# A change to a kernel

A Trainium2 kernel in Tile for eight cores. Each change is traced through the code before it is run; then its result is given, and at the end why.

## The inputs

From the reference program:

~~~python
D_MODEL = 1024
BATCH = 1
SEQ = 256
DEPTH = 2
ATT_HEADS = 8
ATT_HEAD_DIM = 64
ATT_WIDTH = ATT_HEADS * ATT_HEAD_DIM
POOL_GROUPS = 4
POOL_GROUP_DIM = 64
POOL_WIDTH = POOL_GROUPS * POOL_GROUP_DIM
POOL_WINDOWS = (2, 4, 8, 16)
HGRN_HEADS = 4
HGRN_KEY_DIM = 64
HGRN_VAL_DIM = 64
HGRN_WIDTH = HGRN_HEADS * HGRN_KEY_DIM
MIX_WIDTH = ATT_WIDTH + POOL_WIDTH + HGRN_HEADS * HGRN_VAL_DIM
DILATED_GROUPS = ((128, 1), (512, 4), (2048, 16))
NUM_BUCKETS = 32
MAX_DISTANCE = 1024
HGRN_CHUNK = 64
D_FF = 2816
IN_SPLITS = (ATT_WIDTH, ATT_WIDTH, ATT_WIDTH, POOL_WIDTH,
             HGRN_WIDTH, HGRN_HEADS * HGRN_VAL_DIM, HGRN_WIDTH, HGRN_WIDTH,
             HGRN_HEADS * HGRN_VAL_DIM)
IN_COLS = sum(IN_SPLITS)
EPS = 1e-6
NEG = -1e30
kernel_name = "hybrid_dilated_pool_hgrn2_encoder"
_drawn_inputs = setup_float32
def setup_float32(seed: int = 0) -> dict:
    key = jax.random.key(0)
    ks = jax.random.split(key, 20)
    nrm = lambda k, shape, sc: jax.random.normal(k, shape, jnp.float32) * sc
    return {
        "x": nrm(ks[0], (BATCH, SEQ, D_MODEL), 1.0),
        "ffn1_norm": 1.0 + nrm(ks[1], (DEPTH, D_MODEL), 0.1),
        "ffn1_w_gate": nrm(ks[2], (DEPTH, D_MODEL, D_FF), D_MODEL ** -0.5),
        "ffn1_w_up": nrm(ks[3], (DEPTH, D_MODEL, D_FF), D_MODEL ** -0.5),
        "ffn1_w_down": nrm(ks[4], (DEPTH, D_FF, D_MODEL), D_FF ** -0.5),
        "mix_norm": 1.0 + nrm(ks[5], (DEPTH, D_MODEL), 0.1),
        "w_in": nrm(ks[6], (DEPTH, D_MODEL, IN_COLS), D_MODEL ** -0.5),
        "q_norm": 1.0 + nrm(ks[7], (DEPTH, ATT_HEADS, ATT_HEAD_DIM), 0.1),
        "k_norm": 1.0 + nrm(ks[8], (DEPTH, ATT_HEADS, ATT_HEAD_DIM), 0.1),
        "rel_bias": nrm(ks[9], (NUM_BUCKETS, ATT_HEADS), 0.5),
        "pool_w": nrm(ks[10], (DEPTH, POOL_GROUPS, POOL_GROUP_DIM, POOL_GROUP_DIM), POOL_GROUP_DIM ** -0.5),
        "pool_scale": 1.0 + nrm(ks[11], (DEPTH, POOL_WIDTH), 0.1),
        "hgrn_lb_logits": nrm(ks[12], (2, DEPTH, HGRN_WIDTH), 1.0),
        "hgrn_norm": 1.0 + nrm(ks[13], (DEPTH, HGRN_VAL_DIM), 0.1),
        "w_out": nrm(ks[14], (DEPTH, MIX_WIDTH, D_MODEL), MIX_WIDTH ** -0.5),
        "ffn2_norm": 1.0 + nrm(ks[15], (DEPTH, D_MODEL), 0.1),
        "ffn2_w_gate": nrm(ks[16], (DEPTH, D_MODEL, D_FF), D_MODEL ** -0.5),
        "ffn2_w_up": nrm(ks[17], (DEPTH, D_MODEL, D_FF), D_MODEL ** -0.5),
        "ffn2_w_down": nrm(ks[18], (DEPTH, D_FF, D_MODEL), D_FF ** -0.5),
    }
def setup_float32(seed=0):
    import zlib
    import numpy as np
    out = dict(_drawn_inputs(seed))
    spreads = {}
    factors = {'q_norm': 4.349, 'k_norm': 4.621}
    for name, (base, spread) in spreads.items():
        noise = np.random.default_rng([zlib.crc32(name.encode()), seed]).standard_normal(out[name].shape)
        drawn = base * np.exp(spread * noise) if base else spread * noise
        out[name] = __import__('jax').numpy.asarray(drawn.astype(out[name].dtype))
    for name, factor in factors.items():
        out[name] = (out[name] * factor).astype(out[name].dtype)
    return out
def setup_inputs():
    return {k: jnp.asarray(v).astype(jnp.bfloat16) for k, v in setup_float32(0).items()}
~~~

## The kernel

This version passes the check below. Parts that the changes do not touch are left out, as marked.

~~~python
import math
import ml_dtypes
import numpy as np
import concourse.bass as bass
from concourse import mybir
bf = mybir.dt.bfloat16
f32 = mybir.dt.float32
u8 = mybir.dt.uint8
ALU = mybir.AluOpType
AF = mybir.ActivationFunctionType
A3 = ("core_a", "core_b", "hbm")
G8 = [list(range(8))]
EPS = 1e-6
BF = ml_dtypes.bfloat16
EXPT = "natural_log_exp_and_others"
FFT = ((0, 128), (128, 128), (256, 96))
ZMIN = -10.0
CH = 32
SUB = 16
NCH = 256 // CH
def input_shard_spec():
    col = (None, None, A3)
# ... lines 23 to 36 left out
def _tables():
    rel = np.arange(512) - 255
    cnt = (np.abs(rel) <= 64).astype(int) + (rel % 4 == 0) + (rel % 16 == 0)
    oh = np.zeros((34, 512), np.float32)
    oh[_bucket(rel), np.arange(512)] = 1.0
    lc = np.where(cnt > 0, np.log(np.maximum(cnt, 1)), -1e30)
    oh[32] = lc.astype(BF).astype(np.float32)
    oh[33] = np.where(cnt > 0, lc - oh[32], 0.0)
    t = np.arange(256)
    pool = np.zeros((4, 256, 256), np.float32)
    for g, w in enumerate((2, 4, 8, 16)):
        lo = np.clip(t - w // 2, 0, 256)
        hi = np.clip(t + w - w // 2, 0, 256)
        pool[g] = ((t[:, None] >= lo) & (t[:, None] < hi)) / (hi - lo) - np.eye(256)
    i = np.arange(128)
    sub, blk, odd = i // SUB, i // CH, (i // SUB) % 2
    s, c = i[:, None], i[None]
    same = sub[:, None] == sub[None]
    cross = blk[:, None] == blk[None]
    m1f = (same & (s <= c) & (odd[None] == 0)) | (cross & (odd[None] == 1) & (odd[:, None] == 0))
    m1b = (same & (s >= c) & (odd[None] == 1)) | (cross & (odd[None] == 0) & (odd[:, None] == 1))
    m2f = (same & (s <= c))[:, odd == 1]
    m2b = (same & (s >= c))[:, odd == 0]
    msk = np.concatenate([m1f, m1b, m2f, m2b], 1).astype(np.uint8)
    cb = np.zeros((128, 128 + 128 // CH), np.float32)
    cb[:, 0:128] = (i[:, None] // 64 == i[None] // 64) / 64.0
    cb[:, 128:] = i[:, None] // CH == np.arange(128 // CH)[None]
    sg = np.stack([np.where(i < 64, 1.0, -1.0), np.where(i < 64, -1.0, 1.0)], 1).astype(np.float32)
    return oh.astype(BF), pool.reshape(1024, 256).astype(BF), msk, cb.astype(BF), sg
class K:
    def __init__(self, tc, ins, outs):
        self.tc, self.nc, self.ins, self.outs = tc, tc.nc, ins, outs
        self.n = self.xi = 0
        self.pend = []
        self.loads = []
    def tile(self, shape, dt, name):
        return self.cp.tile(shape, dt, name=name)
    def wt(self, shape, dt, tag, bufs=2):
        self.n += 1
        return self.wp.tile(shape, dt, name=f"{tag}_{self.n}", tag=tag, bufs=bufs)
    def bank(self, dt=f32, tag="b"):
        self.n += 1
        return self.ps.tile([128, 512 if dt == f32 else 1024], dt, name=f"{tag}{self.n}", tag=tag, bufs=2 if tag == "d" else 3)
    def dep(self, inst, prev, cls):
        self.tc.add_manual_dep(
            inst.ins, prev.ins.name, mybir.DependencyInfo(cls, mybir.DependencyReason.DATA), reason="order")
    def table(self, name):
        self.nc.scalar.preload_act_table_set(name)
    def load(self, n, gate=None):
        for _ in range(min(n, len(self.loads))):
            out, src = self.loads.pop(0)()
            d = self.nc.sync.dma_start(out=out, in_=src)
            if gate is not None:
                self.dep(d, gate, mybir.DependencyClass.Sync)
    def load_ffn(self, nm, l):
        ins = self.ins
        W = {}
        def alloc():
            W["g"] = self.wt([128, 8, 352], bf, "wg", 3)
            W["u"] = self.wt([128, 8, 352], bf, "wu", 3)
            W["d"] = self.wt([128, 3, 1024], bf, "wd", 3)
        def piece(key, k0):
            def go():
                if not W:
                    alloc()
                if key != "d":
                    src = ins[f"{nm}_w_{'gate' if key == 'g' else 'up'}"][l].rearrange("(k p) f -> p k f", p=128)
                    return W[key][:, k0:k0 + 2, :], src[:, k0:k0 + 2, :]
                w = FFT[k0][1]
                return W["d"][0:w, k0, :], ins[f"{nm}_w_down"][l][128 * k0:128 * k0 + w, :]
            return go
        self.loads += [piece("u", k) for k in (0, 2, 4, 6)] + [piece("g", k) for k in (0, 2, 4, 6)]
        self.loads += [piece("d", k) for k in range(3)]
        return W
    def load_mix(self, l):
        ins, pid, h2 = self.ins, self.pid, self.h2
        m = {}
        wi = m["wi"] = self.tile([128, 8, 512], bf, f"wi{l}")
        wo = m["wo"] = self.tile([128, 1024], bf, f"wo{l}")
        src = ins["w_in"][l].rearrange("(k p) f -> p k f", p=128)
        cols = [(128, 2304 + h2 * 64, 64), (192, 2560 + h2 * 64, 64),
                (320, 1024 + pid * 64, 64), (384, 2048 + pid * 32, 32), (416, 2048 + 32 + h2 * 128 - pid * 32, 32),
                (448, 1536 + pid * 32, 32), (480, 2816 + pid * 32, 32),
                (0, pid * 64, 64), (64, 512 + pid * 64, 64), (256, 1792 + h2 * 64, 64)]
        def piece(o, s, w):
            return lambda: (wi[:, :, o:o + w], src[:, :, bass.ds(s, w)])
        wsrc = ins["w_out"][l]
        self.loads.append(lambda: (wo[64:96, :], wsrc[bass.ds(768 + pid * 32, 32), :]))
        self.loads += [piece(*c) for c in cols]
        self.loads.append(lambda: (wo[0:64, :], wsrc[bass.ds(pid * 64, 64), :]))
        return m
    def consts(self):
        nc = self.nc
        self.table("silu_and_others")
        self.idb = self.tile([128, 128], bf, "idb")
        self.idf = self.tile([128, 128], f32, "idf")
        for t in (self.idb, self.idf):
            nc.gpsimd.memset(t[:], 0.0)
            nc.gpsimd.affine_select(out=t[:], in_=t[:], compare_op=ALU.not_equal, fill=1.0,
                                    base=0, pattern=[[-1, 128]], channel_multiplier=1)
        self.onesb = self.tile([128, 128], bf, "onesb")
        nc.vector.memset(self.onesb[:], 1.0)
        self.onesf = self.tile([128, 128], f32, "onesf")
        nc.vector.memset(self.onesf[:], 1.0)
        self.mhalf = self.tile([128, 1], f32, "mhalf")
        nc.vector.memset(self.mhalf[:], -0.5)
        self.o1024 = self.tile([128, 1], bf, "o1024")
        nc.vector.memset(self.o1024[:], 1.0 / 1024)
    def load_x(self):
        nc, ins, q = self.nc, self.ins, self.nc.sync
        x = ins["x"][0].rearrange("(a p) d -> p a d", p=128)
        self.xt = self.wt([128, 2, 1024], bf, "Dx", 1)
        self.gx = self.wt([128, 1024], bf, "S", 1)
        self.xo = self.tile([128, 2, 128], bf, "xo")
        q.dma_start(out=self.xt[:, 0, :], in_=x[:, 0, :])
        q.dma_start(out=self.gx[:], in_=ins["ffn1_norm"][0:1, :].to_broadcast([128, 1024]))
    def load_own(self):
        nc, ins, q = self.nc, self.ins, self.nc.sync
        x = ins["x"][0].rearrange("(a p) d -> p a d", p=128)
        q.dma_start(out=self.xt[:, 1, :], in_=x[:, 1, :])
        q.dma_start(out=self.xo[:], in_=x[:, :, bass.ds(self.pid * 128, 128)])
        self.gnb = self.tile([128, 6], bf, "gn")
        for i, nm in enumerate(("ffn1_norm", "mix_norm", "ffn2_norm")):
            q.dma_start(out=self.gnb[:, 2 * i:2 * i + 2],
                        in_=ins[nm].rearrange("l d -> d l")[bass.ds(self.pid * 128, 128), :])
    def x_src(self, a):
        nc = self.nc
        ss = self.wt([128, 1], f32, "ss")
        sq = self.wt([128, 1024], bf, "xsq", 1)
        nc.scalar.activation(sq[:], self.xt[:, a, :], AF.Square, scale=1.0 / 32, accum_out=ss[:])
        xg = self.wt([128, 1024], bf, "xg")
        nc.vector.tensor_tensor(out=xg[:], in0=self.xt[:, a, :], in1=self.gx[:], op=ALU.mult)
        nc.vector.tensor_scalar(out=ss[:], in0=ss[:], scalar1=EPS, scalar2=None, op0=ALU.add)
        st = self.stat_pre(ss)
        p = self.bank(bf)
        for k in range(8):
            nc.tensor.transpose(p[:, k * 128:k * 128 + 128], xg[:, k * 128:k * 128 + 128], self.idb[:])
        hT = self.wt([128, 1024], bf, "hT")
        nc.vector.tensor_copy(hT[:, 0:512], p[:, 0:512])
        nc.scalar.copy(hT[:, 512:1024], p[:, 512:1024])
        return (lambda k: hT[:, k * 128:k * 128 + 128]), st
    def own(self):
        nc = self.nc
        self.h = [None, None]
        self.gn = self.tile([128, 6], f32, "gnf")
        nc.vector.tensor_copy(self.gn[:], self.gnb[:])
        for a in range(2):
            po = self.bank(bf, "d")
            nc.tensor.transpose(po[:, 0:128], self.xo[:, a, :], self.idb[:])
            self.h[a] = self.wt([128, 128], f32, "h", 6)
            nc.vector.tensor_copy(self.h[a][:], po[:, 0:128])
    def load_consts(self):
        nc, ins, pid, h2, q = self.nc, self.ins, self.pid, self.h2, self.nc.sync
        oh, pool, msk, cb, sg = _tables()
        ohd = nc.inline_tensor(oh, name="ohtab")
        poold = nc.inline_tensor(pool, name="pooltab")
        mskd = nc.inline_tensor(msk, name="msktab")
        cbd = nc.inline_tensor(cb, name="cbtab")
        sgd = nc.inline_tensor(sg, name="sgtab")
        self.oh = self.wt([34, 512], bf, "o2", 1)
        self.rb = self.tile([32, 1], bf, "rb")
        self.msk = self.tile([128, 384], u8, "msk")
        self.cb = self.tile([128, 128 + 128 // CH], bf, "cb")
        self.bo, self.bmask = self.cb[:, 0:128], self.cb[:, 128:]
        self.sg = self.tile([128, 2], f32, "sg")
        self.pm = self.tile([128, 2, 256], bf, "pm")
        self.lg = self.tile([128, 2], bf, "lg")
        q.dma_start(out=self.oh[:], in_=ohd[:])
        q.dma_start(out=self.rb[:], in_=ins["rel_bias"][:, bass.ds(pid, 1)])
        q.dma_start(out=self.msk[:], in_=mskd[:])
        q.dma_start(out=self.cb[:], in_=cbd[:])
        q.dma_start(out=self.sg[:], in_=sgd[:])
        q.dma_start(out=self.pm[:], in_=poold[bass.ds(h2 * 256, 256), :].rearrange("(a p) t -> p a t", p=128))
        for d in range(2):
            q.dma_start(out=self.lg[64 * d:64 * d + 64, :],
                        in_=ins["hgrn_lb_logits"][d].rearrange("l c -> c l")[bass.ds(h2 * 64, 64), :])
    def load_small(self, l, m):
        ins, pid, h2, q = self.ins, self.pid, self.h2, self.nc.sync
        gb = m["gb"] = self.tile([128, 2], bf, f"gqk_b{l}")
        q.dma_start(out=gb[0:64, 0:1], in_=ins["q_norm"][l].rearrange("h d -> d h")[:, bass.ds(pid, 1)])
        q.dma_start(out=gb[64:128, 0:1], in_=ins["k_norm"][l].rearrange("h d -> d h")[:, bass.ds(pid, 1)])
        q.dma_start(out=gb[64:96, 1:2], in_=ins["hgrn_norm"][l].rearrange("(d o) -> d o", o=1)[bass.ds(pid % 2 * 32, 32), :])
        pw = m["pw"] = self.tile([32, 64], bf, f"pw{l}")
        q.dma_start(out=pw[:], in_=ins["pool_w"][l].rearrange("g c d -> (g c) d")[bass.ds(pid * 32, 32), :])
        psc = m["psc"] = self.tile([64, 1], bf, f"psc{l}")
        q.dma_start(out=psc[:], in_=ins["pool_scale"][l].rearrange("(d o) -> d o", o=1)[bass.ds(h2 * 64, 64), :])
        wop = m["wop"] = self.wt([64, 1024], bf, "wop", 1)
        q.dma_start(out=wop[:], in_=ins["w_out"][l][bass.ds(512 + h2 * 64, 64), :])
    def small_mix(self, m):
        nc = self.nc
        gb = m["gb"]
        g = m["gqk"] = self.wt([128, 2], f32, "gqk", 2)
        nc.vector.tensor_scalar(out=g[0:64, 0:1], in0=gb[0:64, 0:1], scalar1=0.125, scalar2=None, op0=ALU.mult)
        nc.vector.tensor_copy(g[64:128, 0:1], gb[64:128, 0:1])
        nc.vector.tensor_copy(g[64:96, 1:2], gb[64:96, 1:2])
        wo = m["wo"]
        nc.gpsimd.tensor_scalar(out=wo[64:96, :], in0=wo[64:96, :], scalar1=g[64:96, 1:2], scalar2=None, op0=ALU.mult)
        pscf = self.wt([64, 1], f32, "pscf")
        nc.vector.tensor_copy(pscf[:], m["psc"][:])
        pt = self.bank(bf, "d")
        nc.tensor.transpose(pt[0:64, 0:32], m["pw"][:], self.idb[0:32, 0:32])
        pwT = self.wt([64, 32], bf, "pwT")
        nc.vector.tensor_scalar(out=pwT[:], in0=pt[0:64, 0:32], scalar1=pscf[:], scalar2=None, op0=ALU.mult)
        for hh in range(2):
            pp = self.bank(tag="d")
            nc.tensor.matmul(pp[96:128, :], pwT[:], m["wop"][:, hh * 512:hh * 512 + 512], start=True, stop=True)
            nc.scalar.copy(m["wo"][96:128, hh * 512:hh * 512 + 512], pp[96:128, :])
    def bias_table(self):
        nc = self.nc
        tb = self.tile([34, 128], bf, "tb")
        nc.gpsimd.memset(tb[:], 1.0)
        rbf = self.tile([32, 1], f32, "rbf")
        nc.vector.tensor_copy(rbf[:], self.rb[:])
        nc.vector.tensor_scalar(out=tb[0:32, :], in0=tb[0:32, :], scalar1=rbf[:], scalar2=None, op0=ALU.mult)
        pb = self.bank(tag="d")
        nc.tensor.matmul(pb[:], tb[:], self.oh[:], start=True, stop=True)
        vb = self.wt([128, 512], f32, "xg", 2)
        nc.scalar.copy(vb[:], pb[:])
        dr = nc.dram_tensor("bias_scratch", [128 * 512], f32)
        nc.sync.dma_start(out=dr[:].rearrange("(p f) -> p f", p=128), in_=vb[:])
        self.T = self.tile([128, 384], f32, "Tbias")
        nc.sync.dma_start(out=self.T[:], in_=bass.AP(dr, 127, [[511, 128], [1, 384]]))
    def lower_bounds(self):
        nc = self.nc
        df = self.tile([128, 1], f32, "lbd")
        nc.vector.tensor_tensor(out=df[:], in0=self.lg[:, 0:1], in1=self.lg[:, 1:2], op=ALU.subtract)
        nc.vector.tensor_scalar(out=df[:], in0=df[:], scalar1=60.0, scalar2=None, op0=ALU.min)
        ex = self.tile([128, 1], f32, "lbe")
        nc.scalar.activation(ex[:], df[:], AF.Exp)
        nc.vector.tensor_scalar(out=ex[:], in0=ex[:], scalar1=1.0, scalar2=None, op0=ALU.add)
        lb1 = self.tile([128, 1], f32, "lb1")
        nc.vector.reciprocal(lb1[:], ex[:])
        om1 = self.tile([128, 1], f32, "om1")
        nc.vector.tensor_scalar(out=om1[:], in0=lb1[:], scalar1=-1.0, scalar2=1.0, op0=ALU.mult, op1=ALU.add)
        no1 = self.tile([128, 1], f32, "no1")
        nc.vector.tensor_scalar(out=no1[:], in0=om1[:], scalar1=-1.0, scalar2=None, op0=ALU.mult)
        self.lb = (lb1, om1, no1)
    def zero_tiles(self):
        nc = self.nc
        z = self.zt = {}
        self.ones = self.tile([128, 128], bf, "ones_scan")
        nc.gpsimd.memset(self.ones[:], 1.0)
        for nm, shp, dt in (("C", [128, 257], f32), ("qhf", [128, 256], bf), ("qhb", [128, 256], bf),
                            ("q2f", [128, 128], bf), ("q2b", [128, 128], bf), ("afb", [128, 2, 352], bf),
                            ("kh", [128, 256], bf), ("Ds", [128, NCH], f32), ("dE", [128, NCH, 3], f32)):
            z[nm] = self.tile(shp, dt, "z" + nm)
            nc.gpsimd.memset(z[nm][:], 0.0)
        z["vblk"] = self.tile([128, 2, 64, NCH // 2], bf, "zvblk")
    def stat_pre(self, ms, mix=False):
        nc = self.nc
        r = self.wt([128, 1], f32, "rcol", 4)
        nc.gpsimd.tensor_tensor(out=r[:], in0=ms[:], in1=self.mhalf[:], op=ALU.pow)
        dv = None
        if mix:
            dv = self.wt([128, 128], bf, "dv", 4)
            nc.vector.tensor_scalar(out=dv[:], in0=self.idf[:], scalar1=ms[:], scalar2=EPS, op0=ALU.mult, op1=ALU.mult)
        dg = self.wt([128, 128], f32, "diag")
        nc.vector.tensor_scalar(out=dg[:], in0=self.idf[:], scalar1=r[:], scalar2=None, op0=ALU.mult)
        return r, dg, dv
    def stat_mm(self, st):
        nc = self.nc
        p = self.bank(tag="d")
        self.g_stat = nc.tensor.matmul(p[:, 0:128], self.onesf[:], st[1][:], start=True, stop=True)
        R = self.wt([128, 128], f32, "R", 4)
        nc.scalar.copy(R[:], p[:, 0:128])
        return R
    def ss_of(self, ev):
        nc = self.nc
        ss = self.wt([128, 1], f32, "ss")
        self.g_ss = nc.vector.tensor_reduce(out=ss[:], in_=ev[:, :, ev.shape[2] - 1], axis=mybir.AxisListType.X, op=ALU.add)
        return ss
    def bv(self, ev):
        return ev[:, :, 0:64].bitcast(bf)
    def a2a(self, part):
        i = self.xi
        self.xi += 1
        rv = self.abuf.pop(0)
        self.cc.remote_dma_broadcast_einops(rv[:], part[:], remote_sem=self.cc.sems[i], rearrange="R p S f -> S p R f")
        self.cc.wait_inc(self.cc.sems[i], 16, acquire=[rv[:]])
        return rv
    def bcast(self, pay):
        i = self.xi
        self.xi += 1
        rv = self.bbuf.pop(0)
        self.cc.remote_dma_broadcast_einops(rv[:], pay[:], remote_sem=self.cc.sems[i], repeat="R p f -> S p R f")
        self.cc.wait_inc(self.cc.sems[i], 16, acquire=[rv[:]])
        return rv
    def out_proj(self, lhs, rhs, nk, mid=None):
        nc = self.nc
        part = self.wt([128, 8, 128], bf, "part", 3)
        for j0, j1, eng in ((0, 3, "a"), (3, 6, "v"), (6, 8, "a")):
            p = self.bank(tag="m")
            for j in range(j0, j1):
                for t in range(nk):
                    nc.tensor.matmul(p[:, (j - j0) * 128:(j - j0) * 128 + 128], lhs(t, j), rhs(t), start=(t == 0), stop=(t == nk - 1))
            dst = part[:, j0:j1, :].rearrange("p j f -> p (j f)")
            (nc.scalar.copy if eng == "a" else nc.vector.tensor_copy)(dst, p[:, 0:(j1 - j0) * 128])
            if j0 == 0 and mid:
                mid()
        return self.a2a(part)
    def red_mm(self, rv):
        p = self.bank(tag="d")
        for r in range(8):
            self.g_red = self.nc.tensor.matmul(p[:, 0:128], self.idb[:], rv[:, r, :], start=(r == 0), stop=(r == 7))
        return p
    def red_ev(self, a, p, coef, gi):
        nc = self.nc
        if gi is None:
            pay = self.wt([128, 128], bf, "payf", 2)
            nc.vector.scalar_tensor_tensor(out=pay[:], in0=p[:, 0:128], scalar=coef, in1=self.h[a][:], op0=ALU.mult, op1=ALU.add)
            return lambda: self.bcast(pay)
        hn = self.wt([128, 128], f32, "h", 6)
        nc.vector.scalar_tensor_tensor(out=hn[:], in0=p[:, 0:128], scalar=coef, in1=self.h[a][:], op0=ALU.mult, op1=ALU.add)
        self.h[a] = hn
        lo = gi in (2, 3)
        n = 129 if lo else 65
        pt = self.wt([128, n], f32, f"pay{n}", 2)
        pay = pt[:, 0:64].bitcast(bf)
# ... lines 355 to 360 left out
        def send():
            nc.tensor.matmul(p[:, 256:257], sq[:], self.o1024[:], start=True, stop=True)
            nc.vector.tensor_scalar(out=pt[:, n - 1:n], in0=p[:, 256:257], scalar1=EPS / 8, scalar2=None, op0=ALU.add)
            return self.bcast(pt)
        return send
    def fill(self, n):
        p = self.bank(tag="d")
        for _ in range(n):
            self.nc.tensor.matmul(p[:], self.idb[:], self.warm[:], start=True, stop=True)
    def flush_mm(self):
        rv, coef, gi, out = self.pend
        self.pend = (self.red_mm(rv), coef, gi, out)
    def flush_ev(self):
        p, coef, gi, out = self.pend
        self.pend = None
# ... lines 376 to 378 left out
        return go
    def gu_mm(self, hT, W, t, mid=None):
        nc = self.nc
        o, w = FFT[t]
        p = self.bank()
        for k in range(8):
            nc.tensor.matmul(p[0:w, 128:256], W["u"][:, k, o:o + w], hT(k), start=(k == 0), stop=(k == 7))
        if mid:
            mid()
        for k in range(8):
            nc.tensor.matmul(p[0:w, 0:128], W["g"][:, k, o:o + w], hT(k), start=(k == 0), stop=(k == 7))
        return p
    def gu_ev(self, p, R, t):
        nc = self.nc
        w = FFT[t][1]
        g = self.wt([128, 128], f32, "g", 3)
        nc.vector.tensor_tensor(out=g[0:w, :], in0=p[0:w, 0:128], in1=R[0:w, :], op=ALU.mult)
        s = self.wt([128, 128], bf, "s", 3)
        nc.scalar.activation(s[0:w, :], g[0:w, :], AF.Silu)
        u = self.wt([128, 128], bf, "u", 3)
        nc.vector.tensor_tensor(out=u[0:w, :], in0=p[0:w, 128:256], in1=R[0:w, :], op=ALU.mult)
        return s, u, w
    def gu_mul(self, e, at, t):
        s, u, w = e
        return self.nc.vector.tensor_tensor(out=at[0:w, t, :], in0=s[0:w, :], in1=u[0:w, :], op=ALU.mult)
    def dn(self, W, at, mid):
        return self.out_proj(lambda t, j: W["d"][0:FFT[t][1], t, j * 128:j * 128 + 128],
                             lambda t: at[0:FFT[t][1], t, :], 3, mid)
    def half_in(self, ev):
        if callable(ev):
            return ev()
        st = self.stat_pre(self.ss_of(ev))
        self.load(4, self.g_ss)
        E = self.bv(ev)
        return (lambda k: E[:, k, :]), st
    def ffn(self, ev, W, gi, both, table=None, hook=None):
        nxt = [None, None]
        at = [self.wt([128, 3, 128], bf, "at", 4) for _ in range(2)]
        def rest(a, hT, st, p0):
            R = []
            p1 = self.gu_mm(hT, W, 1, lambda: R.append(self.stat_mm(st)))
            e0 = self.gu_ev(p0, R[0], 0)
            p2 = self.gu_mm(hT, W, 2)
            e1 = self.gu_ev(p1, R[0], 1)
            self.gu_mul(e0, at[a], 0)
            e2 = self.gu_ev(p2, R[0], 2)
            self.gu_mul(e1, at[a], 1)
            return e2
        hT, st = self.half_in(ev[0])
        p0 = self.gu_mm(hT, W, 0)
        in1 = ev[1]() if callable(ev[1]) else None
        e2 = rest(0, hT, st, p0)
        if both:
            hT, st = in1 or self.half_in(ev[1])
            p0 = self.gu_mm(hT, W, 0)
            self.gu_mul(e2, at[0], 2)
            rv0 = self.dn(W, at[0], None)
        else:
            self.flush_mm()
            self.gu_mul(e2, at[0], 2)
            send = self.flush_ev()
            rv0 = self.dn(W, at[0], send)
            hT, st = self.half_in(ev[1])
            p0 = self.gu_mm(hT, W, 0)
        if hook:
            hook()
        e2 = rest(1, hT, st, p0)
        p = self.red_mm(rv0)
        self.gu_mul(e2, at[1], 2)
        send0 = self.red_ev(0, p, 0.5, gi)
        def mid():
            nxt[0] = send0()
        rv1 = self.dn(W, at[1], mid)
        if table:
            self.table(table)
        self.pend = (rv1, 0.5, gi, nxt)
        return nxt
    def mixer(self, l, ev, m, gi):
        nc, z = self.nc, self.zt
        wi, wo = m["wi"], m["wo"]
        g = m["gqk"]
        lb1, om1, no1 = self.lb if l else (None, None, None)
        sg, ns = (self.sg[:, 1:2], self.sg[:, 0:1]) if l == 0 else (self.sg[:, 0:1], self.sg[:, 1:2])
        es = -1.0 if l == 0 else 1.0
        H = NCH // 2
        T2, TK, X1 = [self.bank(tag="m") for _ in range(3)]
        T1, T3 = X1[:, 0:256], X1[:, 256:512]
        f = lambda nm, rows=128, dt=f32, cols=256: self.wt([rows, cols], dt, nm, 1)
        V = self.wt([128, 2, 192], bf, "V", 1)
        zf, e, s, Gt, kk = f("zf"), f("e"), f("sgm"), f("G"), f("kk")
# ... lines 469 to 471 left out
        Y = self.wt([128, 2, 128], bf, "Y", 1)
# ... lines 473 to 476 left out
        E = self.wt([128, NCH, 3], f32, "E", 1)
        sub4 = lambda t: t.rearrange("p (j u t) -> p j u t", u=2, t=SUB)
        st, R, dv, P = [None] * 2, [None] * 2, [None] * 2, [None] * 2
        nc.gpsimd.memset(dE[0:64, H - 1, 0:2], 0.0)
        def sl(a):
            return slice(a * 128, a * 128 + 128)
# ... lines 483 to 519 left out
        def decay(a):
            c = sl(a)
            nc.vector.tensor_tensor_scan(out=C[:, a * 128 + 1:a * 128 + 129], data0=self.ones[:], data1=Gt[:, c],
                                         initial=(C[:, 128:129] if a else 0.0), op0=ALU.mult, op1=ALU.add)
            j0, j1 = a * H, a * H + H
            f0, f1 = (0, H - 1) if a == 0 else (H - 1, NCH - 1)
            b0, b1 = (1, H) if a == 0 else (H, NCH)
            for q, o in ((slice(0, 64), 1), (slice(64, 128), 0)):
                nc.vector.tensor_tensor(out=x[q, c].rearrange("p (j t) -> p j t", t=SUB),
                                        in0=C[q, a * 128 + o:a * 128 + o + 128].rearrange("p (j t) -> p j t", t=SUB),
                                        in1=ref[q, 2 * j0:2 * j1].unsqueeze(2).to_broadcast([64, 2 * H, SUB]), op=ALU.subtract)
            q = slice(0, 64)
            nc.vector.tensor_tensor(out=dE[q, f0:f1, 0:2], in0=ref2[q, f0 + 1:f1 + 1, 0:1].to_broadcast([64, f1 - f0, 2]),
                                    in1=ref2[q, f0:f1, :], op=ALU.subtract)
            q = slice(64, 128)
            nc.vector.tensor_tensor(out=dE[q, b0:b1, 0:2], in0=ref2[q, b0:b1, :],
                                    in1=ref2[q, b0 - 1:b1 - 1, 1:2].to_broadcast([64, b1 - b0, 2]), op=ALU.subtract)
            nc.vector.tensor_tensor(out=dE[:, j0:j1, 2:3], in0=ref2[:, j0:j1, 1:2], in1=ref2[:, j0:j1, 0:1], op=ALU.subtract)
            nc.scalar.activation(Ek[:, c], x[:, c], AF.Exp, scale=ns)
            e0 = 0 if a == 0 else H - 1
            nc.scalar.activation(E[:, e0:j1, :], dE[:, e0:j1, :], AF.Exp, scale=es)
        def keys(a):
            c = sl(a)
            nc.vector.tensor_tensor(out=kt[:, c], in0=kk[:, c], in1=Ek[:, c], op=ALU.mult)
            f0, f1 = (0, H - 1) if a == 0 else (H - 1, NCH - 1)
            b0, b1 = (1, H) if a == 0 else (H, NCH)
            for q, u0, u1 in ((slice(0, 64), f0, f1), (slice(64, 128), b0, b1)):
                nc.vector.tensor_tensor(out=sub4(kh[:])[q, u0:u1], in0=sub4(kt[:])[q, u0:u1],
                                        in1=E[q, u0:u1, 0:2].unsqueeze(3).to_broadcast([64, u1 - u0, 2, SUB]), op=ALU.mult)
        def queries(a):
            c = sl(a)
            j0, j1 = a * H, a * H + H
            for q in (slice(0, 64), slice(64, 128)):
                nc.scalar.copy(hq[q, c], T3[0:64, c])
            nc.scalar.activation(Eq[:, c], x[:, c], AF.Exp, scale=sg)
            for nm, q, u in (("f", slice(0, 64), 1), ("b", slice(64, 128), 0)):
                q2 = z["q2" + nm][q, a * 64:a * 64 + 64].rearrange("p (j t) -> p j t", t=SUB)
                nc.gpsimd.tensor_tensor(out=q2, in0=sub4(hq[:])[q, j0:j1, u, :], in1=sub4(Eq[:])[q, j0:j1, u, :], op=ALU.mult)
                qh = sub4(z["qh" + nm][:])
                nc.vector.tensor_tensor(out=qh[q, j0:j1, 1 - u, :], in0=sub4(hq[:])[q, j0:j1, 1 - u, :],
                                        in1=sub4(Eq[:])[q, j0:j1, 1 - u, :], op=ALU.mult)
                nc.gpsimd.tensor_tensor(out=qh[q, j0:j1, u, :], in0=q2, in1=E[q, j0:j1, 2:3].to_broadcast([64, H, SUB]), op=ALU.mult)
        def intra(a):
            c = sl(a)
            pa = self.bank()
            for i, nm in enumerate("fb"):
                nc.tensor.matmul(pa[:, 128 * i:128 * i + 128], kt[:, c], z["qh" + nm][:, c], start=True, stop=True)
            for i, nm in enumerate("fb"):
                nc.tensor.matmul(pa[:, 256 + 64 * i:320 + 64 * i], kt[:, c], z["q2" + nm][:, a * 64:a * 64 + 64], start=True, stop=True)
            nc.vector.copy_predicated(z["afb"][:, a, :].rearrange("p (d w) -> p d w", d=2)[:, :, 0:128],
                                      self.msk[:, 0:256].rearrange("p (d w) -> p d w", d=2),
                                      pa[:, 0:256].rearrange("p (d w) -> p d w", d=2))
            o = z["afb"][:, a, 16:336].rearrange("p (d j t) -> p d j t", d=2, t=CH)[:, :, 0:H, 0:SUB]
            nc.vector.copy_predicated(o, self.msk[:, 256:384].rearrange("p (d j t) -> p d j t", d=2, t=SUB),
                                      pa[:, 256:384].rearrange("p (d j t) -> p d j t", d=2, t=SUB))
        def vblock(a):
            nc.gpsimd.tensor_tensor(out=z["vblk"][:, a, :, :], in0=V[:, a, 64:128].unsqueeze(2).to_broadcast([128, 64, H]),
                                    in1=self.bmask.unsqueeze(1).to_broadcast([128, 64, H]), op=ALU.mult)
        def gate():
            zc = self.wt([128, 2, 32], f32, "zc", 1)
            nc.gpsimd.tensor_scalar(out=zc[:], in0=V[:, :, 160:192], scalar1=-40.0, scalar2=None, op0=ALU.max)
            nc.scalar.activation(zc[:], zc[:], AF.Exp, scale=-1.0)
            nc.scalar.activation(zc[:], zc[:], AF.Ln, bias=1.0)
            nc.scalar.activation(zc[:], zc[:], AF.Exp, scale=-1.0)
            nc.gpsimd.tensor_tensor(out=gz[:], in0=zc[:], in1=V[:, :, 160:192], op=ALU.mult)
        def qk_stat(a):
            c = sl(a)
            pn = self.bank()
            nc.tensor.matmul(pn[:, 0:128], self.bo, sqk[:, c], start=True, stop=False)
            nc.tensor.matmul(pn[:, 0:128], self.onesb[:], dv[a][:], start=False, stop=True)
            nc.scalar.activation(rs[:, c], pn[:, 0:128], AF.Ln)
            nc.scalar.activation(rs[:, c], rs[:, c], AF.Exp, scale=-0.5)
        def qk(a):
            c = sl(a)
            nc.vector.scalar_tensor_tensor(out=kT[:, c], in0=T1[64:128, c], scalar=g[64:128, 0:1], in1=rs[64:128, c],
                                           op0=ALU.mult, op1=ALU.mult)
            nc.vector.scalar_tensor_tensor(out=qT[:, c], in0=T1[0:64, c], scalar=g[0:64, 0:1], in1=rs[0:64, c],
                                           op0=ALU.mult, op1=ALU.mult)
        def scores(a):
            c = sl(a)
            pS = self.bank()
            nc.tensor.matmul(pS[:, 0:256], qT[:, c], kT[:], start=True, stop=True)
            return pS
        def softmax(a, pS):
            sc = self.wt([128, 256], f32, "sc")
            mx = self.wt([128, 1], f32, "mx")
            nc.vector.tensor_tensor_reduce(out=sc[:], in0=pS[:, 0:256], in1=self.T[:, 128 - 128 * a:384 - 128 * a], scale=1.0,
                                           scalar=-3e38, op0=ALU.add, op1=ALU.max, accum_out=mx[:])
            nm = self.wt([128, 1], f32, "nm")
            nc.vector.tensor_scalar(out=nm[:], in0=mx[:], scalar1=-1.0, scalar2=None, op0=ALU.mult)
            P = self.wt([128, 256], bf, "P")
            ls = self.wt([128, 1], f32, "ls")
            nc.scalar.activation(P[:], sc[:], AF.Exp, bias=nm[:], accum_out=ls[:])
            return P, ls
        def probs(P):
            pP = self.bank(bf)
            for b in range(2):
                nc.tensor.transpose(pP[:, b * 128:b * 128 + 128], P[:, b * 128:b * 128 + 128], self.idb[:])
            PT = self.wt([128, 256], bf, "PT")
            nc.vector.tensor_copy(PT[:], pP[:, 0:256])
            return PT
        def attend(a, PT, ls, O):
            for b in range(2):
                nc.tensor.matmul(O[:, 128 + 64 * a:192 + 64 * a], PT[:, b * 128:b * 128 + 128], V[:, b, 0:64], start=(b == 0), stop=(b == 1))
            il = self.wt([128, 1], f32, "il")
            nc.vector.reciprocal(il[:], ls[:])
            nc.vector.tensor_scalar(out=Y[:, a, 0:64], in0=O[:, 128 + 64 * a:192 + 64 * a], scalar1=il[:], scalar2=None, op0=ALU.mult)
        proj(0)
        decay(0)
        vblock(0)
        keys(0)
        proj(1)
        self.load(16, self.g_stat)
        queries(0)
        qk_stat(0)
        qk(0)
        decay(1)
        vblock(1)
        keys(1)
        qk_stat(1)
        pt = self.bank(bf)
        for a in range(2):
            nc.tensor.transpose(pt[:, a * 128:a * 128 + 128], kh[:, sl(a)], self.idb[:])
        khT = self.wt([128, 2, 128], bf, "khT", 1)
        nc.scalar.copy(khT[:], pt[:, 0:256].rearrange("p (a c) -> p a c", a=2))
        Ds = z["Ds"]
        Dx = self.wt([128, 64, NCH], f32, "Dx", 1)
        nc.gpsimd.tensor_copy(Ds[0:64, 1:NCH - 1], E[0:64, 1:NCH - 1, 0])
        nc.gpsimd.tensor_copy(Ds[64:128, 1:NCH - 1], E[64:128, NCH - 2:0:-1, 1])
        nc.gpsimd.tensor_copy(Dx[:], Ds[:].unsqueeze(1).to_broadcast([128, 64, NCH]))
        dS = self.bank(tag="d")
        dS3 = dS[:].rearrange("p (v j) -> p v j", j=NCH)
        for a in range(2):
            nc.tensor.matmul(dS3[0:64, :, a * H:a * H + H], khT[:, a, 0:64], z["vblk"][:, a, :, :], start=True, stop=True)
            nc.tensor.matmul(dS3[64:128, :, H - a * H:2 * H - a * H], khT[:, a, 64:128], z["vblk"][:, a, :, ::-1], start=True, stop=True)
        qk(1)
        queries(1)
        intra(0)
        gate()
        if l == 0:
            self.lower_bounds()
        pS = [scores(a) for a in range(2)]
        S = self.wt([128, 64, NCH], bf, "S", 1)
        nc.vector.tensor_tensor_scan(out=S[:].rearrange("p v j -> p (v j)"), data0=Dx[:].rearrange("p v j -> p (v j)"),
                                     data1=dS[:], initial=0.0, op0=ALU.mult, op1=ALU.add)
        intra(1)
        sm = [softmax(a, pS[a]) for a in range(2)]
        O = self.bank(tag="m")
        for a in range(2):
            o = O[:, 64 * a:64 * a + 64]
            nc.tensor.matmul(o, z["afb"][:, a, 0:128], V[:, a, 64:128], start=True, stop=False)
            for jj in range(H):
                j = a * H + jj
# ... lines 673 to 676 left out
                if j < NCH - 1:
                    nc.tensor.matmul(o[q], z["qhb"][:, cj], S[:, :, NCH - 2 - j], start=False, stop=False)
            nc.tensor.matmul(o, z["afb"][:, a, 176:304], V[:, a, 64:128], start=False, stop=True)
        ssq = self.wt([128, 2], f32, "ssq", 1)
        osq = self.wt([128, 64], bf, "osq", 2)
        rs2 = self.wt([128, 2], f32, "rs2", 1)
        for a in range(2):
            nc.scalar.activation(osq[:], O[:, 64 * a:64 * a + 64], AF.Square, scale=0.125, accum_out=ssq[:, a:a + 1])
        nc.gpsimd.tensor_tensor(out=ssq[:], in0=ssq[:], in1=em[:], op=ALU.add)
        nc.gpsimd.tensor_tensor(out=rs2[:], in0=ssq[:], in1=self.mhalf[:].to_broadcast([128, 2]), op=ALU.pow)
        PT = [probs(sm[a][0]) for a in range(2)]
        pU = self.bank()
        for a in range(2):
            for b in range(2):
                nc.tensor.matmul(pU[:, 32 * a:32 * a + 32], self.pm[:, b, sl(a)], V[:, b, 128:160], start=(b == 0), stop=(b == 1))
        nc.scalar.copy(Y[:, :, 96:128], pU[:, 0:64].rearrange("p (a c) -> p a c", a=2))
        rv = []
        for a in range(2):
            attend(a, PT[a], sm[a][1], O)
            nc.vector.scalar_tensor_tensor(out=Y[:, a, 64:96], in0=O[:, 64 * a:64 * a + 32], scalar=rs2[:, a:a + 1],
                                           in1=gz[:, a, :], op0=ALU.mult, op1=ALU.mult)
            pY = self.bank(bf)
            nc.tensor.transpose(pY[:, 0:128], Y[:, a, :], self.idb[:])
            yT = self.wt([128, 128], bf, "yT")
            nc.vector.tensor_copy(yT[:], pY[:, 0:128])
            rv.append(self.out_proj(lambda t, j: wo[:, j * 128:j * 128 + 128], lambda t: yT[:], 1))
        nxt = []
        for a in range(2):
            p = self.red_mm(rv[a])
            nxt.append(self.red_ev(a, p, 1.0, gi)())
        self.table("silu_and_others")
        return nxt
    def final(self, ev):
        nc = self.nc
        out = self.outs[0][0].rearrange("(a p) d -> p a d", p=128)
        for a in range(2):
            if a:
                self.flush_mm()
                self.flush_ev()()
            p = self.bank(bf)
            for k in range(8):
                nc.tensor.transpose(p[:, k * 128:k * 128 + 128], ev[a][:, k, :], self.idb[:])
            o = self.wt([128, 1024], bf, "hT")
            nc.vector.tensor_copy(o[:, 0:512], p[:, 0:512])
            nc.scalar.copy(o[:, 512:1024], p[:, 512:1024])
            nc.sync.dma_start(out=out[:, a, :], in_=o[:])
def kernel(tc, ins, outs):
    k = K(tc, ins, outs)
    nc = tc.nc
    k.pid = nc.partition_id()
    k.h2 = k.pid // 2
    with tc.sbuf_pool(name="cp", bufs=1) as k.cp, tc.sbuf_pool(name="wp", bufs=2) as k.wp, \
            tc.psum_pool(name="ps", bufs=3) as k.ps:
        k.abuf = [k.tile([128, 8, 128], bf, f"ra{i}") for i in range(12)]
        k.bbuf = [k.tile([128, 8, 129 if i in (0, 1, 6, 7) else 65], f32, f"rb{i}") if i < 10 else
                  k.tile([128, 8, 128], bf, f"rb{i}") for i in range(12)]
        with tc.collective(replica_groups=G8, shared_outs=[b[:] for b in k.abuf + k.bbuf], sems=24) as k.cc, \
                tc.manual_schedule():
            k.load_x()
            k.consts()
            W = {("1", 0): k.load_ffn("ffn1", 0)}
            k.load(8)
            k.load_own()
            k.load(3)
            M = [k.load_mix(0)]
            k.load_consts()
            k.load_small(0, M[0])
            k.load(6)
            hT = k.x_src(0)
            def second():
                return k.x_src(1)
            def hook0():
                k.load(6, k.g_stat)
                W["2", 0] = k.load_ffn("ffn2", 0)
                W["1", 1] = k.load_ffn("ffn1", 1)
                M.append(k.load_mix(1))
                W["2", 1] = k.load_ffn("ffn2", 1)
                k.load(4, k.g_stat)
                k.own()
                k.zero_tiles()
                k.bias_table()
                k.small_mix(M[0])
            ev = k.ffn([lambda: hT, second], W["1", 0], 2, True, EXPT, hook0)
            ev = k.mixer(0, ev, M[0], 4)
            k.load_small(1, M[1])
            ev = k.ffn(ev, W["2", 0], 1, True)
            def small1():
                k.small_mix(M[1])
            ev = k.ffn(ev, W["1", 1], 3, False, EXPT, small1)
            ev = k.mixer(1, ev, M[1], 5)
            ev = k.ffn(ev, W["2", 1], None, True)
            k.final(ev)
~~~

## The check

Each version is built for the chip and then run in the instruction-level simulator with its race detector on. The run must end, and the outputs must be finite and agree with the reference within bounds. A version can fail by a data race, a semaphore race, a deadlock, NaN or inf, wrong values, a read of memory that it has not written, or a refusal by the build. The simulator fills memory that was never written with NaN and refuses most reads of bytes that still belong to an earlier tile. Tile gives a tile its slot at its first write; tiles of one tag take their slots in the order in which the code first writes them, while other ready work may be reordered; a deadlock over slots is found when the kernel is built.

## Change 1, to the kernel above

~~~diff
--- before.py
+++ after.py
@@ -138,6 +138,10 @@
         nc.vector.memset(self.onesb[:], 1.0)
         self.onesf = self.tile([128, 128], f32, "onesf")
         nc.vector.memset(self.onesf[:], 1.0)
+        self.warm = self.tile([128, 512], bf, "warm")
+        nc.vector.memset(self.warm[:], 0.0)
+        self.tb = self.tile([34, 128], bf, "tb")
+        nc.vector.memset(self.tb[:], 1.0)
         self.mhalf = self.tile([128, 1], f32, "mhalf")
         nc.vector.memset(self.mhalf[:], -0.5)
         self.o1024 = self.tile([128, 1], bf, "o1024")
@@ -168,13 +172,14 @@
         nc.vector.tensor_tensor(out=xg[:], in0=self.xt[:, a, :], in1=self.gx[:], op=ALU.mult)
         nc.vector.tensor_scalar(out=ss[:], in0=ss[:], scalar1=EPS, scalar2=None, op0=ALU.add)
         st = self.stat_pre(ss)
-        p = self.bank(bf)
-        for k in range(8):
-            nc.tensor.transpose(p[:, k * 128:k * 128 + 128], xg[:, k * 128:k * 128 + 128], self.idb[:])
         hT = self.wt([128, 1024], bf, "hT")
-        nc.vector.tensor_copy(hT[:, 0:512], p[:, 0:512])
-        nc.scalar.copy(hT[:, 512:1024], p[:, 512:1024])
-        return (lambda k: hT[:, k * 128:k * 128 + 128]), st
+        def turn():
+            p = self.bank(bf, "m")
+            for k in range(8):
+                nc.tensor.transpose(p[:, k * 128:k * 128 + 128], xg[:, k * 128:k * 128 + 128], self.idb[:])
+            nc.vector.tensor_copy(hT[:, 0:512], p[:, 0:512])
+            nc.scalar.copy(hT[:, 512:1024], p[:, 512:1024])
+        return (lambda k: hT[:, k * 128:k * 128 + 128]), st, turn
     def own(self):
         nc = self.nc
         self.h = [None, None]
@@ -186,7 +191,7 @@
             self.h[a] = self.wt([128, 128], f32, "h", 6)
             nc.vector.tensor_copy(self.h[a][:], po[:, 0:128])
     def load_consts(self):
-        nc, ins, pid, h2, q = self.nc, self.ins, self.pid, self.h2, self.nc.sync
+        nc, ins, pid, h2, q = self.nc, self.ins, self.pid, self.h2, self.nc.gpsimd
         oh, pool, msk, cb, sg = _tables()
         ohd = nc.inline_tensor(oh, name="ohtab")
         poold = nc.inline_tensor(pool, name="pooltab")
@@ -211,7 +216,7 @@
             q.dma_start(out=self.lg[64 * d:64 * d + 64, :],
                         in_=ins["hgrn_lb_logits"][d].rearrange("l c -> c l")[bass.ds(h2 * 64, 64), :])
     def load_small(self, l, m):
-        ins, pid, h2, q = self.ins, self.pid, self.h2, self.nc.sync
+        ins, pid, h2, q = self.ins, self.pid, self.h2, self.nc.gpsimd
         gb = m["gb"] = self.tile([128, 2], bf, f"gqk_b{l}")
         q.dma_start(out=gb[0:64, 0:1], in_=ins["q_norm"][l].rearrange("h d -> d h")[:, bass.ds(pid, 1)])
         q.dma_start(out=gb[64:128, 0:1], in_=ins["k_norm"][l].rearrange("h d -> d h")[:, bass.ds(pid, 1)])
@@ -230,7 +235,7 @@
         nc.vector.tensor_copy(g[64:128, 0:1], gb[64:128, 0:1])
         nc.vector.tensor_copy(g[64:96, 1:2], gb[64:96, 1:2])
         wo = m["wo"]
-        nc.gpsimd.tensor_scalar(out=wo[64:96, :], in0=wo[64:96, :], scalar1=g[64:96, 1:2], scalar2=None, op0=ALU.mult)
+        nc.vector.tensor_scalar(out=wo[64:96, :], in0=wo[64:96, :], scalar1=g[64:96, 1:2], scalar2=None, op0=ALU.mult)
         pscf = self.wt([64, 1], f32, "pscf")
         nc.vector.tensor_copy(pscf[:], m["psc"][:])
         pt = self.bank(bf, "d")
@@ -243,8 +248,7 @@
             nc.scalar.copy(m["wo"][96:128, hh * 512:hh * 512 + 512], pp[96:128, :])
     def bias_table(self):
         nc = self.nc
-        tb = self.tile([34, 128], bf, "tb")
-        nc.gpsimd.memset(tb[:], 1.0)
+        tb = self.tb
         rbf = self.tile([32, 1], f32, "rbf")
         nc.vector.tensor_copy(rbf[:], self.rb[:])
         nc.vector.tensor_scalar(out=tb[0:32, :], in0=tb[0:32, :], scalar1=rbf[:], scalar2=None, op0=ALU.mult)
@@ -366,7 +370,7 @@
     def fill(self, n):
         p = self.bank(tag="d")
         for _ in range(n):
-            self.nc.tensor.matmul(p[:], self.idb[:], self.warm[:], start=True, stop=True)
+            self.nc.tensor.matmul(p[:], self.warm[:, 0:128], self.warm[:], start=True, stop=True)
     def flush_mm(self):
         rv, coef, gi, out = self.pend
         self.pend = (self.red_mm(rv), coef, gi, out)
@@ -408,28 +412,30 @@
         if callable(ev):
             return ev()
         st = self.stat_pre(self.ss_of(ev))
-        self.load(4, self.g_ss)
+        self.load(5, self.g_ss)
         E = self.bv(ev)
         return (lambda k: E[:, k, :]), st
     def ffn(self, ev, W, gi, both, table=None, hook=None):
         nxt = [None, None]
         at = [self.wt([128, 3, 128], bf, "at", 4) for _ in range(2)]
-        def rest(a, hT, st, p0):
+        def rest(a, hT, st, p0, turn=None):
             R = []
             p1 = self.gu_mm(hT, W, 1, lambda: R.append(self.stat_mm(st)))
             e0 = self.gu_ev(p0, R[0], 0)
+            if turn:
+                turn()
             p2 = self.gu_mm(hT, W, 2)
             e1 = self.gu_ev(p1, R[0], 1)
             self.gu_mul(e0, at[a], 0)
             e2 = self.gu_ev(p2, R[0], 2)
             self.gu_mul(e1, at[a], 1)
             return e2
-        hT, st = self.half_in(ev[0])
+        hT, st = self.half_in(ev[0])[0:2]
         p0 = self.gu_mm(hT, W, 0)
         in1 = ev[1]() if callable(ev[1]) else None
-        e2 = rest(0, hT, st, p0)
+        e2 = rest(0, hT, st, p0, in1 and in1[2])
         if both:
-            hT, st = in1 or self.half_in(ev[1])
+            hT, st = in1[0:2] if in1 else self.half_in(ev[1])
             p0 = self.gu_mm(hT, W, 0)
             self.gu_mul(e2, at[0], 2)
             rv0 = self.dn(W, at[0], None)
@@ -440,8 +446,6 @@
             rv0 = self.dn(W, at[0], send)
             hT, st = self.half_in(ev[1])
             p0 = self.gu_mm(hT, W, 0)
-        if hook:
-            hook()
         e2 = rest(1, hT, st, p0)
         p = self.red_mm(rv0)
         self.gu_mul(e2, at[1], 2)
@@ -449,6 +453,8 @@
         def mid():
             nxt[0] = send0()
         rv1 = self.dn(W, at[1], mid)
+        if hook:
+            hook()
         if table:
             self.table(table)
         self.pend = (rv1, 0.5, gi, nxt)
@@ -546,12 +552,13 @@
             for q, u0, u1 in ((slice(0, 64), f0, f1), (slice(64, 128), b0, b1)):
                 nc.vector.tensor_tensor(out=sub4(kh[:])[q, u0:u1], in0=sub4(kt[:])[q, u0:u1],
                                         in1=E[q, u0:u1, 0:2].unsqueeze(3).to_broadcast([64, u1 - u0, 2, SUB]), op=ALU.mult)
-        def queries(a):
+        def q_exp(a):
             c = sl(a)
-            j0, j1 = a * H, a * H + H
             for q in (slice(0, 64), slice(64, 128)):
                 nc.scalar.copy(hq[q, c], T3[0:64, c])
             nc.scalar.activation(Eq[:, c], x[:, c], AF.Exp, scale=sg)
+        def queries(a):
+            j0, j1 = a * H, a * H + H
             for nm, q, u in (("f", slice(0, 64), 1), ("b", slice(64, 128), 0)):
                 q2 = z["q2" + nm][q, a * 64:a * 64 + 64].rearrange("p (j t) -> p j t", t=SUB)
                 nc.gpsimd.tensor_tensor(out=q2, in0=sub4(hq[:])[q, j0:j1, u, :], in1=sub4(Eq[:])[q, j0:j1, u, :], op=ALU.mult)
@@ -627,15 +634,17 @@
         proj(0)
         decay(0)
         vblock(0)
+        q_exp(0)
+        qk_stat(0)
         keys(0)
+        self.fill(6)
         proj(1)
         self.load(16, self.g_stat)
-        queries(0)
-        qk_stat(0)
-        qk(0)
         decay(1)
         vblock(1)
+        qk(0)
         keys(1)
+        self.fill(8)
         qk_stat(1)
         pt = self.bank(bf)
         for a in range(2):
@@ -647,23 +656,26 @@
         nc.gpsimd.tensor_copy(Ds[0:64, 1:NCH - 1], E[0:64, 1:NCH - 1, 0])
         nc.gpsimd.tensor_copy(Ds[64:128, 1:NCH - 1], E[64:128, NCH - 2:0:-1, 1])
         nc.gpsimd.tensor_copy(Dx[:], Ds[:].unsqueeze(1).to_broadcast([128, 64, NCH]))
+        qk(1)
         dS = self.bank(tag="d")
         dS3 = dS[:].rearrange("p (v j) -> p v j", j=NCH)
         for a in range(2):
             nc.tensor.matmul(dS3[0:64, :, a * H:a * H + H], khT[:, a, 0:64], z["vblk"][:, a, :, :], start=True, stop=True)
             nc.tensor.matmul(dS3[64:128, :, H - a * H:2 * H - a * H], khT[:, a, 64:128], z["vblk"][:, a, :, ::-1], start=True, stop=True)
-        qk(1)
-        queries(1)
-        intra(0)
-        gate()
-        if l == 0:
-            self.lower_bounds()
+        q_exp(1)
+        queries(0)
         pS = [scores(a) for a in range(2)]
         S = self.wt([128, 64, NCH], bf, "S", 1)
         nc.vector.tensor_tensor_scan(out=S[:].rearrange("p v j -> p (v j)"), data0=Dx[:].rearrange("p v j -> p (v j)"),
                                      data1=dS[:], initial=0.0, op0=ALU.mult, op1=ALU.add)
+        queries(1)
+        intra(0)
+        self.fill(4)
+        sm = [softmax(a, pS[a]) for a in range(2)]
         intra(1)
-        sm = [softmax(a, pS[a]) for a in range(2)]
+        gate()
+        if l == 0:
+            self.lower_bounds()
         O = self.bank(tag="m")
         for a in range(2):
             o = O[:, 64 * a:64 * a + 64]
@@ -690,16 +702,19 @@
             for b in range(2):
                 nc.tensor.matmul(pU[:, 32 * a:32 * a + 32], self.pm[:, b, sl(a)], V[:, b, 128:160], start=(b == 0), stop=(b == 1))
         nc.scalar.copy(Y[:, :, 96:128], pU[:, 0:64].rearrange("p (a c) -> p a c", a=2))
-        rv = []
         for a in range(2):
             attend(a, PT[a], sm[a][1], O)
+        for a in range(2):
             nc.vector.scalar_tensor_tensor(out=Y[:, a, 64:96], in0=O[:, 64 * a:64 * a + 32], scalar=rs2[:, a:a + 1],
                                            in1=gz[:, a, :], op0=ALU.mult, op1=ALU.mult)
+        self.fill(6)
+        yT = []
+        for a in range(2):
             pY = self.bank(bf)
             nc.tensor.transpose(pY[:, 0:128], Y[:, a, :], self.idb[:])
-            yT = self.wt([128, 128], bf, "yT")
-            nc.vector.tensor_copy(yT[:], pY[:, 0:128])
-            rv.append(self.out_proj(lambda t, j: wo[:, j * 128:j * 128 + 128], lambda t: yT[:], 1))
+            yT.append(self.wt([128, 128], bf, "yT"))
+            nc.vector.tensor_copy(yT[a][:], pY[:, 0:128])
+        rv = [self.out_proj(lambda t, j: wo[:, j * 128:j * 128 + 128], lambda t: yT[a][:], 1) for a in range(2)]
         nxt = []
         for a in range(2):
             p = self.red_mm(rv[a])
@@ -739,29 +754,32 @@
             k.load_own()
             k.load(3)
             M = [k.load_mix(0)]
-            k.load_consts()
-            k.load_small(0, M[0])
-            k.load(6)
-            hT = k.x_src(0)
+            k.load(7)
+            k.fill(6)
+            first = k.x_src(0)
+            first[2]()
+            k.fill(2)
             def second():
-                return k.x_src(1)
-            def hook0():
-                k.load(6, k.g_stat)
-                W["2", 0] = k.load_ffn("ffn2", 0)
-                W["1", 1] = k.load_ffn("ffn1", 1)
-                M.append(k.load_mix(1))
-                W["2", 1] = k.load_ffn("ffn2", 1)
-                k.load(4, k.g_stat)
+                r = k.x_src(1)
+                k.load_consts()
+                k.load_small(0, M[0])
+                k.zero_tiles()
                 k.own()
-                k.zero_tiles()
+                return r
+            def small0():
                 k.bias_table()
                 k.small_mix(M[0])
-            ev = k.ffn([lambda: hT, second], W["1", 0], 2, True, EXPT, hook0)
+                k.load(5, k.g_red)
+            def small1():
+                k.small_mix(M[1])
+            W["2", 0] = k.load_ffn("ffn2", 0)
+            W["1", 1] = k.load_ffn("ffn1", 1)
+            M.append(k.load_mix(1))
+            W["2", 1] = k.load_ffn("ffn2", 1)
+            ev = k.ffn([lambda: first, second], W["1", 0], 2, True, EXPT, small0)
             ev = k.mixer(0, ev, M[0], 4)
             k.load_small(1, M[1])
             ev = k.ffn(ev, W["2", 0], 1, True)
-            def small1():
-                k.small_mix(M[1])
             ev = k.ffn(ev, W["1", 1], 3, False, EXPT, small1)
             ev = k.mixer(1, ev, M[1], 5)
             ev = k.ffn(ev, W["2", 1], None, True)
~~~

### Trace

**Step 1, the diff in order.**
- `consts`: new tiles `warm` [128,512] and `tb` [34,128], both memset on the Vector engine.
- `x_src`: transposes deferred into `turn()`, bank tag `m` instead of `b`; returns three values.
- `load_consts`, `load_small`: DMAs go from sync to gpsimd.
- `small_mix`: scaling of `wo[64:96]` moves to Vector. `bias_table`: uses `self.tb`.
- `fill`: stationary operand is `warm[:, 0:128]`, tag `d`.
- `half_in`: 5 loads, not 4. `ffn`: `turn` in `rest`, tuple slicing, hook after the second `dn`.
- Mixer: `queries` split into `q_exp` and `queries`; fills, `qk`, `softmax`, `intra`, `gate`, `lower_bounds` reordered; tail loops split.
- `kernel`: load counts and positions of `zero_tiles`, `own`, tables and hooks change.

**Step 2, new names.** Does `fill` read `warm` before a write? `nc.vector.memset(self.warm[:], 0.0)` sits in `consts`, before `k.fill(6)`. Operands are [128,128] and [128,512] bf16, and the output is 512 fp32 columns, one 2 KiB bank. Every fill matmul has start and stop, so nothing accumulates across them. `tb` is set to 1.0 on all 34 rows, then rows 0 to 31 are scaled in place; rows 32 and 33 stay 1.0 as before.

**Step 3, tuple shapes.** `first` is `(fn, st, turn)`; `self.half_in(ev[0])[0:2]` takes two. For a received `ev`, `half_in` returns two, and the slice changes nothing. `second` returns `r`, so `in1[2]` is its turn, and `in1[0:2] if in1 else self.half_in(ev[1])` again yields two. The non-`both` path unpacks two directly, and its `ev` is not callable.

**Step 4, is `hT` written before it is read?** Half 0: `first[2]()` precedes `k.ffn`, hence precedes `gu_mm(hT, W, 0)`. Half 1: `turn()` runs inside `rest(0, ...)`, before the second `gu_mm(hT, W, 0)`. `hT` has two slots for two tiles. `xg` also has two; `vb` in `bias_table` is the third `xg` tile and needs the first released, whose last readers are the transposes in `first[2]()`, already issued. `diag` has two slots for `st` of both halves; no third is made before `stat_mm` of half 0. In tag `m` each turn bank is drained by two copies before `out_proj` asks for banks.

**Step 5, load counts.** `load_ffn` gives 4+4+3 = 11 pieces; `load_mix` gives 1+10+1 = 12. After `load(8)` and `load(3)` the list is empty. `load(7)` sends the `wo[64:96]` piece and six columns; 5 remain. The four calls then append 11+11+12+11 = 45, giving 50. In the first ffn `half_in` returns at `if callable(ev)`, so no load happens there. Then `k.load(5, k.g_red)` in `small0` sends the last four `wi` columns and `wo[0:64]`, before `mixer(0)`. Is `g_red` set? `p = self.red_mm(rv0)` precedes the hook.

Of the 45: `load(16)` in the mixer sends all of ffn2/0 and 5 of ffn1/1. The next ffn adds 5+5, total 26, past the 22 that complete ffn1/1. The ffn1/1 pass adds 10, total 36, past 34, which completes mix 1. `load(16)` in mixer 1 sends the last 9. Any extra `half_in` in the unseen `proj` only brings loads forward. `small_mix(M[1])` reads `wo[64:96]`, piece 23, sent by then.

Tag `wg` has three slots; the fourth set needs the first ffn's set released, long finished when piece 35 is issued.

**Step 6, hook contents moved.** `small0` runs after both `dn` calls and reads `rb`, `oh`, `gb`, `pw`, `psc`, `wop`, all issued by `second()`. `own()` fills `h` and `gn` inside `second`, before `red_ev` reads `self.h[a]`; `xo` and `gnb` come from `load_own`, earlier. `zero_tiles` precedes the mixer. The hook takes `d` banks; the reduction's `p` was finished by `send0` in `mid`. The scalar copies in the hook come before `self.table(EXPT)`; the Trainium skill (ScalarE: Activation LUTs) states that cheap functions such as copy sit in every set.

**Step 7, gpsimd DMAs.** None transposes in the crossbar sense, and sources match destination dtypes, so the software path suits them. The largest count is a few hundred runs. `wop` has one slot; `load_small(1)` follows the matmuls in `small_mix(M[0])`, and Tile carries that wait. `bass.ds(pid, 1)` is now evaluated for gpsimd; `pid` comes from `nc.partition_id()`, whose engine scope is not visible. The Vector scaling of `wo[64:96]` has its scalar at partition 64 as well, one quadrant, legal.

**Step 8, mixer data order.** `q_exp(0)` reads `T3[0:64, 0:128]` and `x[:, 0:128]` before `proj(1)`; `decay(0)` writes that `x`. The writers of `T3`, `sqk` and `dv` are in left-out `proj`; `dv[a]` and the column slices are per half, but those lines are not seen, nor are the tags of `Eq`, `hq` and `rs`.

Does delaying `queries(0)` past `decay(1)` spoil `E`? `queries(0)` reads `E[q, 0:4, 2:3]`. `decay(1)` rewrites `E[:, 3:8, :]`, so index 3 is rewritten. Its input `dE[:, 3, 2]` was set by `decay(0)` over 0:4 and is left alone by `decay(1)`, which sets 4:8. The value is identical. `keys(0)` precedes `decay(1)`. `intra(0)` follows `queries(0)`, and `intra(1)` follows `queries(1)`.

`scores` reads all 256 columns of `kT`; `qk(0)` and `qk(1)` both precede it, each after its `qk_stat`.

**Step 9, banks in the mixer.** Tag `b`, three slots: pn0, pn1, pt, pS0, pS1, pa0, pa1. pS0 and pS1 displace pn0 and pn1, read by ACT earlier; pa0 displaces pt, read by the `khT` copy. pa1 displaces pS0, whose reader `softmax(0)` now stands before `intra(1)`. No cycle.

Tag `d`, two slots: each fill tile has only PE writes and frees itself in order. `dS` is held from its matmuls to the scan, and no other `d` tile intervenes; `fill(4)` follows the scan. `flush` inside `proj` is unseen, but a fill needs no work later than itself.

Tag `m`: `O` displaces T2, TK or X1; the last X1 readers are `qk(1)` and `q_exp(1)`, both earlier.

**Step 10, tail.** `gz` comes from `gate`, before its use; `lower_bounds` still runs in layer 0 and serves layer 1. `yT.append(...)` makes two tiles in a two-slot tag. Does `lambda t: yT[a][:]` bind `a` late? `out_proj` calls `rhs(t)` before returning, while `a` still has its trip's value. `abuf` is popped in the same order, 0 then 1, so collective indices hold.

**Step 11, weighing.** No fault on any printed line. The riskiest new access is `queries(0)` reading `E` after `decay(1)`; `dE[:, j0:j1, 2:3]` with `j0 = 4` closes it. What remains is the unseen `proj` together with the tags of `Eq` and `rs`, where an early first write could form a slot cycle. The forecast is a pass.

Verdict before the run: it passes the check (chance of passing: 77 in 100).

### Result

The version passed the check.

## Why change 1 passed

A near version read memory that it had not written, or went out of bounds:

~~~text
concourse.bass_interp.WorkerFailure: Worker process crashed during simulation: 1 (exit code 1), 2 (exit code 1), 3 (exit code 1), 4 (exit code 1), 5 (exit code 1), 6 (exit code 1), 7 (exit code 1), 8 (exit code 1)
Worker 1 raised RuntimeError: Attempt to read data for sbuf tensor wi1_228 (id: 53) accessed memory that's uninitialized
(The other workers' errors are in this exception's `raised`, and on stderr.)
~~~

From that version to this one:

~~~diff
--- before.py
+++ after.py
@@ -413,5 +413,5 @@
             return ev()
         st = self.stat_pre(self.ss_of(ev))
-        self.load(4, self.g_ss)
+        self.load(5, self.g_ss)
         E = self.bv(ev)
         return (lambda k: E[:, k, :]), st
~~~

The easiest place to break was the counted prefetch. `load` pops pieces in list order, and nothing checks that a reader's pieces have gone. `small0` sends the last five of layer 0's mix, leaving 11 + 11 + 12 + 11 = 45. Layer 1's mix ends at piece 34, and mixer 1 projects before its own `self.load(16, self.g_stat)`.

On the printed lines the version sends 16 in mixer 0, then 5 in each of two `half_in` calls in both following ffns: 16 + 10 + 10 = 36. `self.load(5, self.g_ss)` takes it two pieces past the end of that mix.

The near version's `self.load(4, self.g_ss)` gives 16 + 8 + 8 = 32. Missing are piece 33, the `wi` columns of `(256, 1792 + h2 * 64, 64)`, and piece 34, `wo[0:64]`. The message names `wi1_228` as uninitialized, which fits piece 33; the reader is likely a projection matmul in the left-out `proj`. The rule, that a read of unwritten memory is refused, comes from the check and the message; the counts come from the code.

The kernel before the change also had 4 per `half_in`, but `hook0` added `k.load(4, k.g_stat)` once the 45 were queued: 4 + 16 + 8 + 8 = 36. Change 1 drops that call and raises the per-call count instead.

On a chip. No chip run of this version is shown, and a pass in the simulator leaves that open.

The trace in hindsight. Step 5 decided it: its 50, 45, 26, 36 and 9 all recount, and "past 34, which completes mix 1" is the margin that the near version lacks. Steps 8 and 9 rested partly on left-out `proj`; step 7 left open the scope of `pid` on gpsimd. The pass settles for the build and simulator that no slot cycle formed there and that `bass.ds(pid, 1)` works on that queue. The near run also suggests that `proj` calls no `half_in`: with 8 more loads in mixer 0, 40 pieces would have gone before mixer 1. Step 11 named the `E` read as the riskiest access; the load margin, two pieces past the end of mix 1, was the tighter place.

To carry over. When a change moves or resizes calls that drain a counted prefetch list, total the pieces sent before each consumer and compare that with the index of the last piece it reads, including calls the change removes.
